# A change to a kernel

A Trainium2 kernel in raw Bass. Each change is traced through the code before it is run; then its result is given, and at the end why.

## The inputs

From the reference program:

~~~python
D_MODEL = 1024
BATCH = 1
SEQ = 1024
DEPTH = 1
D_MIX = D_MODEL
D_RWKV = D_MIX // 2
D_CONV = D_MIX - D_RWKV
HEAD_DIM = 64
N_RWKV_HEADS = D_RWKV // HEAD_DIM
N_CONV_GROUPS = D_CONV // HEAD_DIM
W_LORA = 32
A_LORA = 32
V_LORA = 32
G_LORA = 96
CONV_WIDTH = 31
FFN_CONV_WIDTH = 3
D_FF = 2816
GLU_COLS = 2 * D_CONV
RWKV_COLS = 3 * D_RWKV + W_LORA + A_LORA + G_LORA
COLS_FIRST = GLU_COLS + RWKV_COLS
COLS_REST = COLS_FIRST + V_LORA
RMS_EPS = 1e-6
LN_EPS = 1e-5
GN_EPS = 64e-5
CHUNK = 64
N_META = 16
PAD = CHUNK - N_META
A_KDIM = 128
A_HEADS = D_MODEL // A_KDIM
A_FDIM = A_HEADS * A_KDIM
A_WIDTH = D_MODEL // 2
A_VDIM = A_WIDTH // A_HEADS
POOL_WINDOWS = (2, 4, 8, 16)
B_GROUPS = 4
B_WIDTH = D_MODEL // 2
B_GDIM = B_WIDTH // B_GROUPS
N_BRANCH = 2
SPLITS = (A_FDIM, 2 * A_FDIM, 2 * A_FDIM + A_WIDTH, 2 * A_FDIM + 2 * A_WIDTH,
          2 * A_FDIM + 2 * A_WIDTH + B_WIDTH, 2 * A_FDIM + 2 * A_WIDTH + B_WIDTH + D_MODEL)
CONV_W = 3
EPS = 1e-6
def setup_inputs(seed=0):
    out = dict(first_inputs(seed))
    for name, value in second_inputs(seed + 1).items():
        if name != "x":
            out[name + "_2"] = value
    return out
def setup_inputs(seed=0):
    import zlib
    import numpy as np
    out = dict(_drawn_inputs(seed))
    spreads = {}
    factors = {'decay_up': 3.453,
     'lnx_b': 8.0,
     'cconv_b': 4.359,
     'cln_b': 8.0,
     'ffn_conv_b': 6.46,
     'meta_tokens_2': 4.113,
     'lb_logits_2': 3.359,
     'norm1_g_2': 2.817,
     'b_f_2': 8.0,
     'head_norm_g_2': 5.998,
     'conv_b_2': 64.0,
     'pool_scale_2': 2.812,
     'norm2_g_2': 8.0}
    for name, (base, spread) in spreads.items():
        noise = np.random.default_rng([zlib.crc32(name.encode()), seed]).standard_normal(out[name].shape)
        drawn = base * np.exp(spread * noise) if base else spread * noise
        out[name] = __import__('jax').numpy.asarray(drawn.astype(out[name].dtype))
    for name, factor in factors.items():
        out[name] = (out[name] * factor).astype(out[name].dtype)
    return out
~~~

## The kernel

This version passes the check below. Parts that the changes do not touch are left out, as marked.

~~~python
import itertools
from collections import namedtuple
from contextlib import ExitStack
import concourse.bass as bass
from concourse import mybir
import numpy as np
ALU = mybir.AluOpType
ACT = mybir.ActivationFunctionType
AX = mybir.AxisListType
F32 = mybir.dt.float32
F32R = mybir.dt.float32r
P = 128
T = 1024
D = 1024
KD = D // P
NT = T // P
# ... lines 17 to 24 left out
H = 8
# ... lines 26 to 50 left out
PIECES, FIRST, ROWS = param_rows()
# ... lines 52 to 80 left out
        self.sem, self.names, self.before, self.turn, self.next = sem, list(names), list(names), len(names), 0
    def order(self, names):
        self.before, self.names = self.names, list(names)
    def fill(self, eng, j, names):
        assert self.next == len(names)
        self.skip(eng, j, self.turn - len(names))
    def start(self, eng):
        eng.sem_inc(self.sem, self.turn)
    def skip(self, eng, j, n):
        eng.wait_ge(self.sem, (j + 1) * self.turn + self.next)
        eng.sem_inc(self.sem, n)
        self.next = (self.next + n) % self.turn
    def by(self, instruction, name):
        assert self.names[self.next] == name, (self.names[self.next], name)
        self.next = (self.next + 1) % self.turn
        instruction.then_inc(self.sem, 1)
    def wait(self, eng, j, name, back=0):
        names = self.before if back else self.names
        eng.wait_ge(self.sem, (j + 1 - back) * self.turn + names.index(name) + 1)
# ... lines 100 to 113 left out
class Scope:
    used = []
    def __init__(self, nc, tag, side="left", at=None):
        self.nc, self.tag, self.side, self.at, self.ctx = nc, tag, side, at, ExitStack()
# ... lines 118 to 121 left out
    def sb(self, name, shape, dt=F32):
        if self.at is None:
            return self.ctx.enter_context(self.nc.sbuf_tensor(f"{self.tag}_{name}", shape, dt, side=self.side))
# ... lines 125 to 127 left out
    def ps(self, name, shape, dt=F32):
        return self.ctx.enter_context(self.nc.psum_tensor(f"{self.tag}_{name}", shape, dt))
# ... lines 130 to 299 left out
        self.raw = s.sb("w_raw", [P, KD, P])
# ... lines 301 to 303 left out
        self.landed = [s.sem(f"w_landed{e}") for e in range(2)]
# ... lines 305 to 311 left out
    def load(self, sp, n, slot, src, first=False):
# ... lines 313 to 317 left out
    def split_hi(self, nc, act, n, turn, slot, m=P, first=False):
        act.wait_ge(self.landed[slot], 16 * (turn + 1))
        if not first:
            act.wait_ge(self.product_ready, n - 1)
        nc.scalar.activation(self.hi[:, slot, :, 0:m], self.raw_of(n, m), ACT.Copy).then_inc(
            self.hi_ready, 1)
    def split_lo(self, eng, tensor_tensor, n, slot, m=P):
        eng.wait_ge(self.hi_ready, n + 1)
        tensor_tensor(self.lo[:, slot, :, 0:m], self.raw_of(n, m),
                                self.hi[:, slot, :, 0:m], ALU.subtract).then_inc(self.lo_ready, 1)
# ... lines 328 to 335 left out
def first_projections(nc, ins, table, col_mu, col_landed, hi, lo, c, rkv, low, conv, projected, quarter0):
# ... lines 337 to 342 left out
    with Scope(nc, "proj1", at=WEIGHTS1) as s:
# ... lines 344 to 393 left out
        def scalar(act):
# ... lines 395 to 407 left out
            def seed(f):
                act.wait_ge(st.psum_free, 2 * f + 2)
                column, bias = FIRST["cconv_w"] + f, FIRST["cconv_b"] + f
                nc.scalar.activation(conv[:, f, :], c[:, f, 0:T], ACT.Identity, scale=table[:, column:column + 1],
                                     bias=table[:, bias:bias + 1]).then_inc(projected.seeded, 1)
# ... lines 413 to 428 left out
        def vector(dve):
            def split_lo(n):
                st.split_lo(dve, nc.vector.tensor_tensor, n, n % 2, rows(n))
            def shift(n):
                kind, j, m = order[n - GLU]
                dst = rkv[:, j, :] if kind == "rkv" else low[0:m, j, :]
                column = j if kind == "rkv" else 12 + j
# ... lines 436 to 444 left out
            taps = first_taps(nc, dve, table, c, conv, projected)
# ... lines 446 to 468 left out
def first_taps(nc, dve, table, c, conv, projected):
    todo = iter([(f, t) for f in range(4) for t in range(min(f, 1), CONVW)])
    def taps(n):
        for f, t in itertools.islice(todo, n):
            column = FIRST["cconv_w"] + 4 * t + f
            if t == 0:
                bias = FIRST["cconv_b"] + f
# ... lines 476 to 484 left out
RAWS = 3
EARLY = 4
# ... lines 487 to 521 left out
def early_wout_buffers(nc, w, hi, lo, rkv, conv):
    def at(offset, name, dt=F32R):
        return Scope(nc, "wout1", at=offset).sb(name, [P, D], dt)
    raw = [at(offset, f"raw{e}", F32) for e, offset in enumerate(WOUT1_SLOTS[2 * EARLY:])]
# ... lines 526 to 530 left out
def recurrence1(nc, ins, consts, table, ident, rkv, low, c, conv, projected, wout):
    place = quarter_pieces()
    CONSTS_LANDED = 16 * 8
    with Scope(nc, "rec1") as s:
# ... lines 535 to 553 left out
        slots = [WEIGHTS1 + n * KD * P * 4 for n in range(7)]
        lba, xt, lm1, xx, lm0, kk, tt = (at(slots[n]).sb(name, shape) for n, (name, shape) in enumerate((
# ... lines 556 to 731 left out
        def scalar_pieces(act):
# ... lines 733 to 760 left out
            def key_scale(q):
# ... lines 762 to 766 left out
                for pair in range(PAIRS):
                    last = activation(kf[:, pair_cols(pair)], a[:, pair_cols(pair)], ACT.Identity, scale=col("k_a", pair),
                                      bias=keep[:, pair:pair + 1])
# ... lines 770 to 816 left out
            def gains(q):
                for h in range(2):
                    await_taken(act, f"yx{h}", q)
                    for pair in (2 * h, 2 * h + 1):
                        last = activation(sqd[:, pair_cols(pair)], sqd[:, pair_cols(pair)], ACT.Identity,
                                          scale=col("lnx_g", pair), bias=col("lnx_b", pair))
# ... lines 823 to 1568 left out
def project_and_norm(nc, tag, w, hi, lo, x, ident, gain, x_src, following, post_gain=None, x_dst=None,
# ... lines 1570 to 1575 left out
    with Scope(nc, tag, at=WOUT1_REST if early else STAGE) as s:
        if mixed:
# ... lines 1578 to 1580 left out
            raw = [raws.sb(f"raw{e}", [P, D]) for e in range(RAWS)]
            normed = Scope(nc, tag, at=WOUT2_NORMED).sb("normed", [P, 2, D])
            s.at = WOUT2_REST
        else:
            w_hi, w_lo = ([t[order.index(k)][:] for k in range(KD)] for t in (early.w_hi, early.w_lo))
            raw = early.raw
# ... lines 1587 to 1636 left out
        def sync(sp):
            if mixed:
                sp.wait_ge(mixed.o_lo_ready, KD // 2)
            for n in range(done + RAWS if early else 0, KD):
                if n >= RAWS:
                    sp.wait_ge(w_lo_ready, n - RAWS + 1 - done)
                sp.dma_start(raw[n % RAWS][:], w[order[n] * P:(order[n] + 1) * P, :]).then_inc(raw_landed[n % RAWS], 16)
# ... lines 1644 to 1671 left out
        def gpsimd(pool):
            for n in range(done, KD):
# ... lines 1674 to 1679 left out
                nc.gpsimd.tensor_tensor(w_lo[k], raw[n % RAWS][:], w_hi[k], ALU.subtract).then_inc(w_lo_ready, 1)
# ... lines 1681 to 1750 left out
        def scalar(act):
            def statistics(i, src, scratch, col, sums_sem, std_sem):
# ... lines 1753 to 1756 left out
                nc.scalar.activation(std[0:m, col:col + 1], sums[0:m, col:col + 1], ACT.Sqrt, scale=1.0 / D,
                                     bias=eps[0:m, :]).then_inc(std_sem, 1)
# ... lines 1759 to 1789 left out
        def vector(dve):
# ... lines 1791 to 1796 left out
            def split(i):
                dve.wait_ge(hi_ready, i + 1)
                vec.tensor_tensor(lo[:, :, columns(i)], turned_of(i)[:, :, 0:rows(i)], hi[:, :, columns(i)].bitcast(F32),
                                  ALU.subtract).then_inc(lo_ready, 1)
# ... lines 1801 to 1803 left out
            if early:
                for n, k in enumerate(order[done:]):
                    dve.wait_ge(src_hi_ready, n + 1)
                    vec.tensor_tensor(lo[:, k, :], early.sources[k], hi[:, k, :].bitcast(F32), ALU.subtract).then_inc(
# ... lines 1808 to 1851 left out
def feed_forward(nc, tag, ins, table, ident, hi, lo, f, second, post_gain, out_dst, x_src=None, gain=None, meta_src=None,
# ... lines 1853 to 1855 left out
    taps, bias = (FIRST["conv_w_2"], FIRST["conv_b_2"]) if second else (FIRST["ffn_conv_w"], FIRST["ffn_conv_b"])
    wide = F1 // P if second else 2 * F1 // P
    groups = F1 // P
    c0 = META if second else 0
    ctx = 2 if second else 0
    func = ACT.Silu if second else ACT.Gelu_apprx_tanh
    half = KD // 2
    DOWN = [f"down{t}" for t in range(2 * NT)]
# ... lines 1864 to 1876 stand in the diff
        low = Scope(nc, tag, at=LOW)
        r03 = slot.sb("r03", [P, 2, half, P])
# ... lines 1879 to 1882 left out
        S1 = low.sb("S1", [P, half, P])[:]
# ... lines 1884 to 1888 left out
        hid_hi, hid_lo = (s.sb(n, [P, 2, T], F32R) for n in ("hid_hi", "hid_lo"))
        y = s.sb("y", [P, 3 * SPAN] if second else [P, 2, T])
        ug, uu = s.sb("ug", [P, ctx + T]), s.sb("uu", [P, T])
# ... lines 1892 to 1894 left out
        R11, R12, R21, R22 = r03[:, 0], r03[:, 1], r12[:, 0], r12[:, 1]
        slots = [(w03[0][:, 0], w03[1][:, 0]), (w12[0][:, 0], w12[1][:, 0]), (w12[0][:, 1], w12[1][:, 1]),
                 (w03[0][:, 1], w03[1][:, 1])]
        y0 = y[:, 0:T] if second else y[:, 0, :]
        staged = uu[:] if second else y[:, 1, :]
# ... lines 1900 to 1905 left out
        d_raw, xbuf = room[:, 0:2, last_half], room[:, 2, last_half]
# ... lines 1907 to 1910 left out
        bank_b, bank_c = out[1][:, 0, :], out[0][:, 2 if second else 1, :]
# ... lines 1912 to 1931 left out
        late_turned = [] if second else [acc[:, b:b + 2, :].rearrange("p a b -> p (a b)").rearrange("p (k m) -> p k m", k=KD)
                                         for b in (2, 0)]
# ... lines 1934 to 1939 stand in the diff
        hid20 = [T2_[:, e].rearrange("p k m -> p (k m)").rearrange("p (a b) -> p a b", a=2) for e in range(2)]
        last_w = [t[:, e].rearrange("p k m -> p (k m)").rearrange("p (a b) -> p a b", a=2)
# ... lines 1942 to 1945 left out
        spare = ug[:, 0:D]
        normed = y
        landed = {n: s.sem(f"landed{n}") for n in ("11", "12", "21", "22")}
# ... lines 1949 to 1952 left out
        A = Made(s.sem("scalar_made"), act_names)
        V = Made(s.sem("vector_made"), dve_names)
        M = Made(s.sem("tensor_made"), pe_names)
        G = Made(s.sem("pool_made"), pool_names)
# ... lines 1957 to 1965 left out
        if second:
            drained, stored = s.sem("drained"), s.sem("stored")
        else:
            drained, stored, x_ready, lo_ready = join.drained, join.stored, join.x_ready, join.lo_ready
# ... lines 1970 to 1975 left out
        def orders(act_order, pool_order, pe_order, dve_order):
            for made, names in ((A, act_order), (G, pool_order), (M, pe_order), (V, dve_order)):
                made.order(names)
        def turns(eng, turn):
            orders(act_first, pool_first, pe_names, dve_names)
            orders(act_names, pool_names, pe_names, dve_names)
            turn(1, 1, True, first=True)
            orders(act_names, pool_names, pe_names, dve_names)
            turn(2, 0, True)
            with eng.Fori(0, (ALONE - 2) // 2) as h:
# ... lines 1986 to 1991 stand in the diff
        def new_columns(n):
            return slice(META + (n - 1) * P, META + n * P) if n else slice(0, META)
        def new_rows(n):
            return P if n else META
        def load_block(sp, g, name):
            c, k0, dst = {"11": (0, 0, R11), "12": (0, 512, R12), "21": (F1, 0, R21), "22": (F1, 512, R22)}[name]
            sp.dma_start(dst, up[k0:k0 + 512, bass.ds(g * P + c, P)].rearrange("(k p) m -> p k m", p=P)).then_inc(
                landed[name], 16)
# ... lines 2000 to 2009 left out
        def sync(sp):
            def turn(g, par, has_down, first=False, last=False):
# ... lines 2012 to 2015 left out
                if has_down:
                    G.wait(sp, j, "dlo")
                    sp.sem_inc(cleared, 1)
                    load_down(sp, g)
                if not last:
# ... lines 2021 to 2034 stand in the diff
            load_block(sp, 1, "11")
            load_block(sp, 1, "12")
# ... lines 2037 to 2039 left out
            orders(act_first, pool_first, pe_names, dve_names)
            G.wait(sp, 0, "S4")
# ... lines 2042 to 2051 stand in the diff
            sp.wait_ge(last_lo_ready, 2)
            load_last(sp, LAST)
            M.wait(sp, j, "P4")
# ... lines 2055 to 2073 left out
        def plain_split_lo(pool, n):
# ... lines 2075 to 2078 left out
            w, raw = plain_operands(n)
            nc.gpsimd.tensor_tensor(w[1][:], raw[:], w[0][:], ALU.subtract).then_inc(plain_lo, 1)
# ... lines 2081 to 2100 left out
        def t_split_lo(eng, tensor_tensor, t, name, sem):
            eng.wait_ge(t_hi_ready, HI_ORDER.index((t, name)) + 1)
            tensor_tensor(t_part(t, name, 1), t_raw_of(t, name), t_part(t, name, 0).bitcast(F32), ALU.subtract).then_inc(
# ... lines 2104 to 2137 left out
        def gpsimd(pool):
            tt = nc.gpsimd.tensor_tensor
            def split_lo(j, name, slot_, raw, back=0):
                A.wait(pool, j, f"hi_{name}")
                G.by(tt(slots[slot_][1], raw, slots[slot_][0], ALU.subtract), f"lo_{name}")
            def next_group(g, j):
                split_lo(j, "P2", 3, R12)
                pool.wait_ge(landed["21"], (g + 2) * 16)
                pool.wait_ge(landed["22"], (g + 2) * 16)
                G.by(tt(S1, R21, R22, ALU.add), "S1")
                pool.wait_ge(landed["11"], (g + 2) * 16)
                G.wait(pool, j, "S1")
                G.by(tt(R21, R11, R21, ALU.subtract), "S3")
                split_lo(j, "P1", 0, R11)
                G.wait(pool, j, "lo_P1")
# ... lines 2153 to 2170 stand in the diff
            plain_split_lo(pool, 1)
            for t, name in POOL_LO[4:7]:
                t_split_lo(pool, tt, t, name, t_pool_lo)
            pool.wait_ge(t_pool_lo, 7)
            orders(act_first, pool_first, pe_names, dve_names)
            G.start(pool)
            G.skip(pool, 0, 4)
            split_lo(0, "P1", 0, R11)
            for block in ("21", "22", "11"):
                pool.wait_ge(landed[block], 2 * 16)
            G.by(tt(S1, R21, R22, ALU.add), "S1")
            G.wait(pool, 0, "S1")
# ... lines 2183 to 2188 left out
            G.wait(pool, 0, "lo_P2")
            G.by(tt(R12, R12, R11, ALU.subtract), "S4")
            turns(pool, turn)
            for n in range(4):
                pool.wait_ge(last_hi_ready, n + 1)
                if n % 2:
                    tt(last_w[n][:, 1, :], r12_flat, last_w[n][:, 0, :], ALU.subtract).then_inc(last_lo_ready, 1)
                else:
                    tt(last_w[n][:, 1, :].rearrange("p (a b) -> p a b", a=2), d_raw,
                       last_w[n][:, 0, :].rearrange("p (a b) -> p a b", a=2), ALU.subtract).then_inc(last_lo_ready, 1)
# ... lines 2199 to 2228 left out
        def tensor(pe):
# ... lines 2230 to 2245 left out
            def down_tile(par, t):
                i, h = t // 2, t % 2
                for part, (a, b) in enumerate(((hid_hi, d_hi), (hid_lo, d_hi), (hid_hi, d_lo))):
                    mm = nc.tensor.matmul(accs[t % len(accs)], a[:, par, i * P:(i + 1) * P], b[:, h, :],
                                          start=part == 0, stop=part == 2)
                return mm
            def turn(g, par, has_down, first=False, last=False):
# ... lines 2253 to 2259 stand in the diff
                        if first:
                            pe.wait_ge(plain_hid_lo, 1)
                        else:
                            V.wait(pe, j, "hid_lo")
                    for t in range(4 * chunk, 4 * chunk + 4):
                        if t >= len(accs):
                            V.wait(pe, j, f"down{t - len(accs)}")
                        elif t == 0:
                            V.wait(pe, j, DOWN[-1], back=1)
                        M.by(down_tile(1 - par, t), f"down{t}")
                G.wait(pe, j, "lo_P1", back=1)
                A.wait(pe, j, "c11", back=1)
# ... lines 2272 to 2274 left out
                G.wait(pe, j, "lo_P6", back=1)
                V.wait(pe, j, "c21", back=1)
# ... lines 2277 to 2280 left out
                G.wait(pe, j, "lo_P5", back=1)
                V.wait(pe, j, "c12", back=1)
                if first:
                    wait_block(pe, "T1")
                M.by(block_product(2, block_t(T1), [bank_c], True), "P5")
                G.wait(pe, j, "lo_P2", back=1)
                A.wait(pe, j, "x")
                M.by(gate_product(3, half, False), "P2")
                downs(0)
                G.wait(pe, j, "lo_P7")
                V.wait(pe, j, "u2")
                if first:
# ... lines 2293 to 2322 stand in the diff
                if n >= 2:
                    pe.wait_ge(lo_ready, n - 1)
# ... lines 2325 to 2329 left out
            M.start(pe)
# ... lines 2331 to 2335 left out
            orders(act_first, pool_first, pe_names, dve_names)
            M.skip(pe, 0, len(pe_names))
            turns(pe, turn)
            j = turn_of(LAST)
            for k in range(4):
                pe.wait_ge(last_lo_ready, k + 1)
                if k == 3:
# ... lines 2343 to 2350 stand in the diff
            if second:
                V.wait(pe, j, "c21")
# ... lines 2353 to 2360 stand in the diff
                last_product(i)
                turn_tile(i - 1)
            pe.wait_ge(drained, NT - 1)
# ... lines 2364 to 2370 left out
        def plain_split_hi(act, n):
            for name in (("21", "22") if n % 2 else ("11", "12")):
                act.wait_ge(landed[name], 16 * (n // 2 + 1))
            if n:
                act.wait_ge(t_pool_lo, 2)
            w, raw = plain_operands(n)
            nc.scalar.activation(w[0][:], raw[:], ACT.Copy).then_inc(plain_hi, 1)
        def first_hi(act):
            plain_split_hi(act, 0)
        def scalar(act):
            activation = nc.scalar.activation
            def column(g, at, e):
                return table[:, bass.ds(g + (at + e * (F1 // P)), 1)]
            def statistics(n, src, scratch, col, sums_sem, std_sem):
# ... lines 2385 to 2387 left out
                activation(std[0:m, col:col + 1], sums[0:m, col:col + 1], ACT.Sqrt, scale=1.0 / D,
                           bias=eps[0:m, :]).then_inc(std_sem, 1)
            def post_statistics(i):
                act.wait_ge(drained, i + 1)
# ... lines 2392 to 2395 left out
            def split_tile(n):
                act.wait_ge(turned_ready, n + 1)
                activation(new_hi[:, :, new_columns(n)], turned[(n + 1) % 2][:, :, 0:new_rows(n)], ACT.Copy).then_inc(
                    hi_ready, 1)
            def plain_conv(n):
# ... lines 2401 to 2410 left out
                activation(dst, src, ACT.Identity, scale=column(g, taps + 2 * wide, e), bias=column(g, bias, e)).then_inc(
# ... lines 2412 to 2416 left out
            def plain_hidden_hi(g):
# ... lines 2418 to 2422 left out
                activation(hid_hi[:, g % 2, :], staged, ACT.Copy).then_inc(plain_hid_hi, 1)
            def last_split(n):
                if n % 2:
                    act.wait_ge(last_landed, 16 * (n // 2 + 1))
                    src = r12_flat
                else:
                    act.wait_ge(d_landed, 16 * (LAST - 2 + n // 2))
                    src = d_raw
                dst = last_w[n][:, 0, :]
                activation(dst if n % 2 else dst.rearrange("p (a b) -> p a b", a=2), src, ACT.Copy).then_inc(
                    last_hi_ready, 1)
            def turn(g, par, has_down, first=False, last=False):
                j = turn_of(g)
                def split_hi(name, slot_, raw):
                    A.by(activation(slots[slot_][0], raw, ACT.Copy), f"hi_{name}")
                if has_down:
# ... lines 2439 to 2446 stand in the diff
                M.wait(act, j, "P1")
                G.wait(act, j, "S3", back=1)
                split_hi("P7", 0, R21)
                if first:
                    A.skip(act, j, 1)
                else:
                    V.wait(act, j, "hid")
                    M.wait(act, j, "P6")
                    dst = hid20[0][:, 0, :] if last else hid_hi[:, 1 - par, :]
                    A.by(activation(dst, staged, ACT.Copy), "hid_hi")
                M.wait(act, j, "P6")
                G.wait(act, j, "S4", back=1)
                split_hi("P3", 1, R12)
                M.wait(act, j, "P5")
                act.wait_ge(landed["22"], (g + 1) * 16)
                split_hi("P4", 2, R22)
                if last:
                    last_split(0)
                M.wait(act, j, "P2")
                V.wait(act, j, "tapgb", back=1)
                if first:
                    act.wait_ge(t_dve_lo, len(DVE_LO))
                if second:
                    activation(ug[:, 0:2], flat[0][:, 0:2], ACT.Copy)
# ... lines 2471 to 2508 stand in the diff
                t_split_hi(act, t, name)
            act.wait_ge(t_pool_lo, 6)
# ... lines 2511 to 2514 left out
            orders(act_first, pool_first, pe_names, dve_names)
            A.start(act)
            A.skip(act, 0, 7)
            for name, slot_, raw, block in (("P1", 0, R11, "11"), ("P2", 3, R12, "12")):
                act.wait_ge(landed[block], 2 * 16)
# ... lines 2520 to 2526 left out
            G.wait(act, 0, "S2")
# ... lines 2528 to 2530 left out
            A.skip(act, 0, 2 if second else 3)
# ... lines 2532 to 2536 left out
            j = turn_of(LAST)
            if not second:
# ... lines 2539 to 2547 stand in the diff
                return
            split_tile(0)
            following.first_hi(act)
# ... lines 2551 to 2560 left out
            for i in range(4, NT):
                post_statistics(i)
                split_tile(i - 1)
                tile_statistics(i)
            split_tile(NT - 1)
            split_tile(NT)
        def vector(dve):
            vec = nc.vector
            def column(g, at, e):
# ... lines 2570 to 2576 stand in the diff
                vec.reciprocal(inv[0:m, col:col + 1], std[0:m, col:col + 1]).then_inc(inv_sem, 1)
                dve.wait_ge(inv_sem, n + 1)
            def scale(i):
# ... lines 2580 to 2594 left out
            def split_tile(n):
                dve.wait_ge(hi_ready, n + 1)
                cols = new_columns(n)
                vec.tensor_tensor(new_lo[:, :, cols], turned[(n + 1) % 2][:, :, 0:new_rows(n)], new_hi[:, :, cols].bitcast(F32),
                                  ALU.subtract).then_inc(lo_ready, 1)
# ... lines 2600 to 2616 left out
            def plain_hidden(g):
                dve.wait_ge(plain_g, g + 1)
                if second:
# ... lines 2620 to 2624 left out
                    vec.tensor_tensor(staged[:, at:T], flat[1][:, at:T], y[:, 2 * SPAN:3 * SPAN], ALU.mult).then_inc(
# ... lines 2626 to 2628 left out
                else:
                    dve.wait_ge(plain_tap, 2 * g + 2)
                    vec.tensor_tensor(staged, staged, y[:, 0, :], ALU.mult).then_inc(plain_hid, 1)
            def plain_hidden_lo(g):
                dve.wait_ge(plain_hid_hi, g + 1)
                vec.tensor_tensor(hid_lo[:, g % 2, :], staged, hid_hi[:, g % 2, :].bitcast(F32), ALU.subtract).then_inc(
                    plain_hid_lo, 1)
            def add_down(t):
                dst = f[:, t // 2, (t % 2) * 512:(t % 2) * 512 + 512]
# ... lines 2638 to 2646 stand in the diff
                        V.by(add_down(t), f"down{t}")
                def tap(dst, src, e, back, name):
                    at = taps + (2 - back) * wide
                    if second:
                        V.by(vec.scalar_tensor_tensor(dst, src[:, 2 - back:2 - back + T], column(g, at, e), dst, ALU.mult,
                                                      ALU.add), name)
                    else:
                        V.by(vec.scalar_tensor_tensor(dst[:, back:T], src[:, 0:T - back], column(g, at, e), dst[:, back:T],
# ... lines 2655 to 2657 left out
                else:
                    A.wait(dve, j, "gelu", back=1)
                    V.wait(dve, j, "c21" if second else "tapub", back=1)
                    V.by(vec.tensor_tensor(staged, staged, y0, ALU.mult), "hid")
                M.wait(dve, j, "P6")
                A.wait(dve, j, "x")
                late = ug[:, ctx + 512:ctx + T]
                if first:
                    dve.wait_ge(t_dve_lo, len(DVE_LO))
                V.by(vec.tensor_tensor(late, bank_b, xbuf, ALU.add), "u2")
                if first:
                    V.skip(dve, j, 1)
                else:
                    A.wait(dve, j, "hid_hi")
# ... lines 2672 to 2690 stand in the diff
                downs(9, 10)
# ... lines 2692 to 2699 stand in the diff
                    tap(staged, uu, 1, 1, "tapua")
                downs(14)
                if not second:
# ... lines 2703 to 2708 stand in the diff
            V.skip(dve, 0, len(dve_names))
            for t, name in DVE_LO[0:4]:
                t_split_lo(dve, vec.tensor_tensor, t, name, t_dve_lo)
# ... lines 2712 to 2727 left out
            A.wait(dve, j, "gelu")
            V.wait(dve, j, "c21" if second else "tapub")
            vec.tensor_tensor(staged, staged, y0, ALU.mult).then_inc(last_hid, 1)
# ... lines 2731 to 2734 left out
            vec.tensor_tensor(hid20[1][:, 1, :], staged, hid20[1][:, 0, :].bitcast(F32), ALU.subtract).then_inc(
# ... lines 2736 to 2742 left out
            split_tile(0)
            last_drain(0)
            last_drain(1)
            scale(0)
            residual(0)
            scale(1)
            residual(1)
            normalise(1)
# ... lines 2751 to 2761 stand in the diff
            split_tile(NT)
    beginning = FirstUp(first_load, second_load, first_hi, first_lo, first_dense, second_dense, early_hi, early_lo,
                        token_sums, summed, t_step, late_turned)
# ... lines 2765 to 2770 left out
UNITS = 4
UNIT = 2 * P
# ... lines 2773 to 2811 left out
def mixer2(nc, ins, consts, table, ident, hi, lo, proj, oa, ob, join, branch):
    w = ins["w_in_2"][0]
    place = mixer_pieces()
    slots = H * UNITS
# ... lines 2816 to 2818 left out
    with Scope(nc, "mix2", at=STAGE) as s:
        slot = Scope(nc, "mix2", at=SLOT)
        raw = slot.sb("raw", [P, KD, P])
        kt = s.sb("kt", [P, 2, 2, P])
        S = s.sb("S", [P, 2, N])
# ... lines 2824 to 2840 left out
        wide = UNIT + TAIL2
# ... lines 2842 to 2911 left out
        def load_raw(sp, n):
            blk = BLOCKS2[n]
            sp.dma_start(raw[:], w[:, blk * P:(blk + 1) * P].rearrange("(k p) m -> p k m", p=P)).then_inc(raw_landed, 16)
# ... lines 2915 to 2934 left out
        def gpsimd(pool):
            tt = nc.gpsimd.tensor_tensor
            def weight_lo(n):
                pool.wait_ge(hi_ready, n + 1)
                tt(w_lo[n % 2][:], raw[:], w_hi[n % 2][:], ALU.subtract).then_inc(lo_ready, 1)
            def distances(u, l):
# ... lines 2941 to 2953 left out
                tt(d4[:, :, 1, :], a4[:, :, 1, :], ref, ALU.subtract).then_inc(d_ready, 1)
# ... lines 2955 to 2989 left out
        def scalar(act):
# ... lines 2991 to 3032 left out
            def activate_head(h):
                await_block_taken(act, FS + h)
                await_block_taken(act, QS + h)
                activation(sf[:, h % 2, :], sf[:, h % 2, :], ACT.Sigmoid,
                           bias=table[:, FIRST["b_f_2"] + h:FIRST["b_f_2"] + h + 1])
# ... lines 3038 to 3381 left out
        def tensor(pe):
# ... lines 3383 to 3468 left out
            def sums_of(j):
# ... lines 3470 to 3532 left out
def branch_buffers(nc):
    def at(offset, name, shape, dt=F32):
        return Scope(nc, "branch", at=offset).sb(name, shape, dt)
    raw = [at(a, f"raw{e}", [P, KD, P]) for e, a in enumerate((108544, 182528))]
# ... lines 3537 to 3542 left out
def branches(nc, ins, buffers, proj, oa_full, mix_hi, mix_lo, s):
    w = [ins["w_branch_a_2"][0], ins["w_branch_b_2"][0]]
    raw, w_hi, w_lo, gates, oa, ob = buffers
# ... lines 3546 to 3615 left out
        vec = nc.vector
# ... lines 3617 to 3647 left out
        second = [blk2.sb(n, [P, KD, T2P], F32R)[:, :, 0:T2] for n in ("hi", "lo")]
# ... lines 3649 to 3720 left out
~~~

## The check

Each version is built for the chip and then run in the instruction-level simulator with its race detector on. The run must end, and the outputs must be finite and agree with the reference within bounds. A version can fail by a data race, a semaphore race, a deadlock, NaN or inf, wrong values, a read of memory that it has not written, or a refusal by the build. The simulator fills memory that was never written with NaN and refuses most reads of bytes that still belong to an earlier tile. The race detector takes semaphore waits and drains, with what follows from them, as order. Queue order serves between TensorE's matmuls and transposes, except in the row-tile case below; on another engine it does not order a compute instruction's write after an earlier compute instruction's read, whatever the distance. It also counts as data races, when nothing orders them, two engines on one PSUM bank and 32-partition quadrant, reads included; two matmuls from different row tiles of one tiling mode into one bank and quadrant; and two Pool instructions in which different Q7 cores both read or both write the same 16 partitions, the cores being counted from each operand's start partition. A wait on an engine's compute instruction covers its earlier compute instructions. Most reads of SBUF or PSUM bytes last written under another tensor's name are refused, padding included.

## Change 1, to the kernel above

~~~diff
--- before.py
+++ after.py
@@ -1864,13 +1864,21 @@
     CHUNKS = [DOWN[0:4], DOWN[4:8], DOWN[8:12], DOWN[12:16]]
     act_names = ["dhi", "x", "hi_P7", "hid_hi", "hi_P3", "hi_P4", "c11", "hi_P2", "hi_P1", "hi_P6", "convg", "gelu", "hi_P5"]
     pool_names = ["dlo", "lo_P7", "lo_P3", "lo_P4", "lo_P2", "S1", "S3", "lo_P1", "S2", "S4", "lo_P6", "lo_P5"]
-    dve_names = ["hid", "u2", "hid_lo"] + CHUNKS[0] + ["u3", "c22"] + CHUNKS[1] + ["c12", "down8", "tapga", "down9",
+    dve_names = ["hid", "u2", "hid_lo", "s5"] + CHUNKS[0] + ["c22"] + CHUNKS[1] + ["c12", "down8", "tapga", "down9",
                  "down10", "tapgb", "down11", "c21", "down12", "down13"]
     if second:
         dve_names += ["down14", "down15"]
     else:
         act_names += ["convu"]
         dve_names += ["tapua", "down14", "tapub", "down15"]
+    dve_alone = ["hid", "u2", "hid_lo", "lo_P3", "lo_P4", "s5", "c22", "c12", "c21", "tapga", "tapgb"]
+    act_alone = ["x", "hi_P7", "hid_hi", "hi_P3", "hi_P4", "c11", "hi_P2", "hi_P1", "convg", "hi_P6", "hi_P5"]
+    pool_alone = ["lo_P7", "S1", "S3", "lo_P1", "S2", "lo_P6", "lo_P5", "lo_P2", "S4"]
+    pe_alone = ["P1", "P6", "P5", "P2", "P7", "P3", "P4"]
+    if not second:
+        dve_alone += ["tapua", "tapub"]
+        act_alone += ["convu"]
+    act_alone += ["gelu"]
     pe_names = ["P1", "P6", "P5", "P2"] + CHUNKS[0] + ["P7"] + CHUNKS[1] + ["P3"] + CHUNKS[2] + ["P4"] + CHUNKS[3]
     with Scope(nc, tag, at=STAGE if second else STAGE1) as s:
         slot = Scope(nc, tag, at=SLOT)
@@ -1934,6 +1942,7 @@
         y3 = y[:, 0:3 * SPAN].rearrange("p (a b) -> p a b", a=3) if second else None
         a_main = flat[0][:, 2:1022].rearrange("p (a b) -> p a b", a=2)[:, :, 0:256] if second else bank_a
         sums_at = [acc[:, 0:2, :], out[0][:, 0:2, :], out[1][:, 0:2, :]] if second else [acc[:, 0:2, :], acc[:, 2:4, :]]
+        sums_of = [sums_at[i % 3] if second else out[0][:, 0:2, :] if i == 2 else sums_at[i % 2] for i in range(NT)]
         turned = [o[:, 0:2, :].rearrange("p a b -> p (a b)").rearrange("p (f m) -> p f m", f=KD) for o in out]
         tail = Scope(nc, tag, at=t_at + 4 * D)
         post_gains, xs = tail.sb("post_gains", [P, D])[:], tail.sb("xs", [P, 2, D])
@@ -1986,6 +1995,7 @@
                 turn(2 * h + 3, 1, True)
                 turn(2 * h + 4, 0, True)
             for g in range(ALONE + 1, groups):
+                orders(act_alone, pool_alone, pe_alone, dve_alone)
                 turn(g, g % 2, False, last=g == LAST)
         def turn_of(g):
             return g
@@ -2021,14 +2031,14 @@
                     G.wait(sp, j, "lo_P7")
                     sp.sem_inc(cleared, 1)
                     load_block(sp, g + 1, "21")
-                    G.wait(sp, j, "lo_P3")
+                    (G if has_down else V).wait(sp, j, "lo_P3")
                     sp.sem_inc(cleared, 1)
                     load_block(sp, g + 1, "12")
-                    G.wait(sp, j, "lo_P4")
+                    (G if has_down else V).wait(sp, j, "lo_P4")
                     sp.sem_inc(cleared, 1)
                     load_block(sp, g + 1, "22")
                     if not (isinstance(g, int) and g + 2 > LAST):
-                        G.wait(sp, j, "lo_P6")
+                        G.wait(sp, j, "lo_P6" if has_down else "S4")
                         sp.sem_inc(cleared, 1)
                         load_block(sp, g + 2, "11")
             sp.wait_ge(plain_lo, 1)
@@ -2042,10 +2052,11 @@
             load_block(sp, 2, "11")
             turns(sp, turn)
             j = turn_of(LAST)
-            G.wait(sp, j, "lo_P3")
+            V.wait(sp, j, "lo_P3")
             if following is not None:
                 following.first_load(sp)
-            G.wait(sp, j, "lo_P4")
+            G.wait(sp, j, "lo_P7")
+            V.wait(sp, j, "lo_P4")
             load_last(sp, LAST - 2)
             sp.wait_ge(last_lo_ready, 1)
             load_down(sp, LAST - 1)
@@ -2153,18 +2164,34 @@
                 G.by(tt(R11, S1, R11, ALU.subtract), "S2")
                 G.wait(pool, j, "S2")
                 G.by(tt(R12, R12, R11, ALU.subtract), "S4")
+            def next_group_alone(g, j):
+                pool.wait_ge(landed["21"], (g + 2) * 16)
+                pool.wait_ge(landed["22"], (g + 2) * 16)
+                G.by(tt(S1, R21, R22, ALU.add), "S1")
+                pool.wait_ge(landed["11"], (g + 2) * 16)
+                G.wait(pool, j, "S1")
+                G.by(tt(R21, R11, R21, ALU.subtract), "S3")
+                split_lo(j, "P1", 0, R11)
+                G.wait(pool, j, "lo_P1")
+                G.by(tt(R11, S1, R11, ALU.subtract), "S2")
+                split_lo(j, "P6", 1, R11)
+                split_lo(j, "P5", 2, S1)
+                split_lo(j, "P2", 3, R12)
+                G.wait(pool, j, "lo_P2")
+                G.by(tt(R12, R12, R11, ALU.subtract), "S4")
             def turn(g, par, has_down, first=False, last=False):
                 j = turn_of(g)
                 if has_down:
                     A.wait(pool, j, "dhi")
                     G.by(tt(d_lo, d_raw, d_hi, ALU.subtract), "dlo")
-                else:
-                    G.skip(pool, j, 1)
                 split_lo(j, "P7", 0, R21)
+                if not has_down:
+                    if not last:
+                        next_group_alone(g, j)
+                        G.fill(pool, j, pool_alone)
+                    return
                 split_lo(j, "P3", 1, R12)
                 split_lo(j, "P4", 2, R22)
-                if last:
-                    return
                 next_group(g, j)
                 split_lo(j, "P6", 1, R11)
                 split_lo(j, "P5", 2, S1)
@@ -2253,7 +2280,6 @@
                 j = turn_of(g)
                 def downs(chunk):
                     if not has_down:
-                        M.skip(pe, j, 4)
                         return
                     if chunk == 0:
                         G.wait(pe, j, "dlo")
@@ -2293,30 +2319,34 @@
                     wait_block(pe, "T3")
                 M.by(block_product(0, block_t(T3), [bank_b], False), "P7")
                 downs(1)
-                G.wait(pe, j, "lo_P3")
-                V.wait(pe, j, "c22")
+                if has_down:
+                    G.wait(pe, j, "lo_P3")
+                V.wait(pe, j, "s5")
                 M.by(block_product(1, b22, [bank_c], False), "P3")
                 downs(2)
-                G.wait(pe, j, "lo_P4")
-                V.wait(pe, j, "u3")
+                if has_down:
+                    G.wait(pe, j, "lo_P4")
+                V.wait(pe, j, "c22")
                 if first:
                     wait_block(pe, "T4")
                 M.by(block_product(2, block_t(T4), [bank_b], False), "P4")
                 downs(3)
+                if not has_down and not last:
+                    M.fill(pe, j, pe_alone)
             def last_down(i, ks):
                 for h in range(2):
                     for k in ks:
                         a_hi, a_lo = (hid_hi[:, k], hid_lo[:, k]) if k < 2 else (hid20[k - 2][:, 0], hid20[k - 2][:, 1])
                         w = last_w[k]
                         for part, (a, b) in enumerate(((a_hi, w[:, 0]), (a_lo, w[:, 0]), (a_hi, w[:, 1]))):
-                            mm = nc.tensor.matmul(sums_at[i % len(sums_at)][:, h, :], a[:, i * P:(i + 1) * P],
+                            mm = nc.tensor.matmul(sums_of[i][:, h, :], a[:, i * P:(i + 1) * P],
                                                   b[:, 512 * h:512 * h + 512], start=k == 0 and part == 0,
                                                   stop=k == 3 and part == 2)
                 if ks[-1] == 3:
                     mm.then_inc(product_ready, 1)
             def last_product(i):
-                if i >= len(sums_at):
-                    pe.wait_ge(drained, i + 1 - len(sums_at))
+                if i >= 3:
+                    pe.wait_ge(drained, i - 2 if second else i - 1)
                 last_down(i, range(4))
             def turn_tile(n):
                 pe.wait_ge(normed_ready, n + 1)
@@ -2343,8 +2373,8 @@
                     if not second:
                         turn_tile(0)
                     pe.wait_ge(last_hid_lo, 1)
-                for i in range(2):
-                    if k == 0 and second and i:
+                for i in range(2 if second else 3):
+                    if k == 0 and i == (1 if second else 2):
                         A.wait(pe, j, "c11")
                         V.wait(pe, j, "c12")
                     last_down(i, [k])
@@ -2353,8 +2383,8 @@
                 for i in range(2, NT):
                     last_product(i)
                 return
-            last_product(2)
             last_product(3)
+            pe.wait_ge(drained, 3)
             turn_tile(1)
             turn_tile(2)
             for i in range(4, NT):
@@ -2439,8 +2469,6 @@
                     act.wait_ge(d_landed, g * 16)
                     M.wait(act, j, DOWN[-1], back=1)
                     A.by(activation(d_hi, d_raw, ACT.Copy), "dhi")
-                else:
-                    A.skip(act, j, 1)
                 M.wait(act, j, "P1")
                 V.wait(act, j, "c21", back=1)
                 A.by(activation(xbuf.rearrange("p (a b) -> p a b", a=2) if second else xbuf, a_main, ACT.Copy), "x")
@@ -2471,38 +2499,51 @@
                     A.by(activation(ug[:, 2:514].rearrange("p (a b) -> p a b", a=2), a_main, ACT.Copy), "c11")
                 else:
                     A.by(activation(ug[:, 0:512], a_main, ACT.Copy), "c11")
+                def convolve_gate():
+                    V.wait(act, j, "c12")
+                    V.wait(act, j, "hid")
+                    A.wait(act, j, "c11")
+                    A.by(activation(y0, ug[:, ctx:ctx + T], ACT.Identity, scale=column(g, taps + 2 * wide, 0),
+                                    bias=column(g, bias, 0)), "convg")
+                def activate():
+                    V.wait(act, j, "tapgb")
+                    A.by(activation(y0, y0, func), "gelu")
+                def convolve_up():
+                    if not second:
+                        V.wait(act, j, "c21")
+                        V.wait(act, j, "hid_lo")
+                        A.by(activation(staged, uu[:], ACT.Identity, scale=column(g, taps + 2 * wide, 1),
+                                        bias=column(g, bias, 1)), "convu")
                 if last:
-                    A.skip(act, j, 3)
                     last_split(1)
-                else:
-                    act.wait_ge(landed["12"], (g + 2) * 16)
-                    split_hi("P2", 3, R12)
-                    act.wait_ge(landed["11"], (g + 2) * 16)
-                    M.wait(act, j, "P7")
-                    split_hi("P1", 0, R11)
-                    G.wait(act, j, "S2")
-                    M.wait(act, j, "P3")
-                    split_hi("P6", 1, R11)
-                V.wait(act, j, "c12")
-                V.wait(act, j, "hid")
-                A.wait(act, j, "c11")
-                A.by(activation(y0, ug[:, ctx:ctx + T], ACT.Identity, scale=column(g, taps + 2 * wide, 0),
-                                bias=column(g, bias, 0)), "convg")
-                V.wait(act, j, "tapgb")
-                A.by(activation(y0, y0, func), "gelu")
-                if last:
-                    A.skip(act, j, 1)
+                    A.skip(act, j, 2)
+                    convolve_gate()
+                    A.skip(act, j, 2)
                     M.wait(act, j, "P7")
                     last_split(2)
-                else:
-                    G.wait(act, j, "S1")
-                    M.wait(act, j, "P4")
-                    split_hi("P5", 2, S1)
-                if not second:
-                    V.wait(act, j, "c21")
-                    V.wait(act, j, "hid_lo")
-                    A.by(activation(staged, uu[:], ACT.Identity, scale=column(g, taps + 2 * wide, 1),
-                                    bias=column(g, bias, 1)), "convu")
+                    convolve_up()
+                    activate()
+                    return
+                act.wait_ge(landed["12"], (g + 2) * 16)
+                split_hi("P2", 3, R12)
+                act.wait_ge(landed["11"], (g + 2) * 16)
+                M.wait(act, j, "P7")
+                split_hi("P1", 0, R11)
+                if not has_down:
+                    convolve_gate()
+                G.wait(act, j, "S2")
+                M.wait(act, j, "P3")
+                split_hi("P6", 1, R11)
+                if has_down:
+                    convolve_gate()
+                    activate()
+                G.wait(act, j, "S1")
+                M.wait(act, j, "P4")
+                split_hi("P5", 2, S1)
+                convolve_up()
+                if not has_down:
+                    activate()
+                    A.fill(act, j, act_alone)
             for t, name in HI_ORDER[4:6]:
                 t_split_hi(act, t, name)
             for t, name in HI_ORDER[6:8]:
@@ -2539,9 +2580,9 @@
                 act.wait_ge(meta_landed, 16)
                 V.wait(act, j, "tapgb")
                 statistics(0, meta, ug[0:META, 0:D], 0, sums_ready, std_ready)
+            last_split(3)
             act.wait_ge(last_hid, 1)
             activation(hid20[1][:, 0, :], staged, ACT.Copy).then_inc(last_hid_hi, 1)
-            last_split(3)
             if second:
                 for i in range(NT):
                     post_statistics(i)
@@ -2570,7 +2611,7 @@
                 return table[:, bass.ds(g + (at + e * (F1 // P)), 1)]
             def last_drain(i):
                 dve.wait_ge(product_ready, i + 1)
-                vec.tensor_tensor(f[:, i, :], sums_at[i % len(sums_at)].rearrange("p a b -> p (a b)"), f[:, i, :],
+                vec.tensor_tensor(f[:, i, :], sums_of[i].rearrange("p a b -> p (a b)"), f[:, i, :],
                                   ALU.add).then_inc(drained, 1)
             def inverse(n, m, col, std_sem, inv_sem):
                 dve.wait_ge(std_sem, n + 1)
@@ -2638,9 +2679,14 @@
                 return vec.tensor_tensor(dst, accs[t % len(accs)], dst, ALU.add)
             def turn(g, par, has_down, first=False, last=False):
                 j = turn_of(g)
+                def alone_lo(name, slot_, raw):
+                    A.wait(dve, j, f"hi_{name}")
+                    V.by(vec.tensor_tensor(slots[slot_][1], raw, slots[slot_][0].bitcast(F32), ALU.subtract), f"lo_{name}")
+                def sum_21():
+                    M.wait(dve, j, "P4")
+                    V.by(vec.tensor_tensor(uu[:, 0:512], bank_b, xbuf, ALU.add), "c21")
                 def downs(*ts):
                     if not has_down:
-                        V.skip(dve, j, len(ts))
                         return
                     for t in ts:
                         M.wait(dve, j, f"down{t}")
@@ -2672,19 +2718,25 @@
                     hh, hl = ((hid20[0][:, 0, :], hid20[0][:, 1, :]) if last else
                               (hid_hi[:, 1 - par, :], hid_lo[:, 1 - par, :]))
                     V.by(vec.tensor_tensor(hl, staged, hh.bitcast(F32), ALU.subtract), "hid_lo")
-                downs(0, 1, 2, 3)
-                M.wait(dve, j, "P7")
+                if not has_down:
+                    alone_lo("P3", 1, R12)
+                    alone_lo("P4", 2, R22)
+                M.wait(dve, j, "P5")
                 if second and first:
                     dve.wait_ge(plain_hid_lo, 1)
                     dve.wait_ge(plain_hid_hi, 1)
                 elif second:
                     V.wait(dve, j, "hid_lo")
-                V.by(vec.tensor_tensor(uu[:, 512:T], bank_b, xbuf, ALU.add), "u3")
-                V.wait(dve, j, "u3")
-                V.by(vec.tensor_tensor(uu[:, 512:T], bank_c, uu[:, 512:T], ALU.add), "c22")
+                V.by(vec.tensor_tensor(uu[:, 512:T], bank_c, xbuf, ALU.add), "s5")
+                downs(0, 1, 2, 3)
+                M.wait(dve, j, "P7")
+                V.wait(dve, j, "s5")
+                V.by(vec.tensor_tensor(uu[:, 512:T], bank_b, uu[:, 512:T], ALU.add), "c22")
                 downs(4, 5, 6, 7)
                 M.wait(dve, j, "P3")
                 V.by(vec.tensor_tensor(late, bank_c, late, ALU.add), "c12")
+                if not has_down:
+                    sum_21()
                 downs(8)
                 A.wait(dve, j, "convg")
                 tap(y0, ug, 0, 1, "tapga")
@@ -2692,8 +2744,8 @@
                 V.wait(dve, j, "tapga")
                 tap(y0, ug, 0, 2, "tapgb")
                 downs(11)
-                M.wait(dve, j, "P4")
-                V.by(vec.tensor_tensor(uu[:, 0:512], bank_b, xbuf, ALU.add), "c21")
+                if has_down:
+                    sum_21()
                 downs(12, 13)
                 if not second:
                     A.wait(dve, j, "convu")
@@ -2703,6 +2755,8 @@
                     V.wait(dve, j, "tapua")
                     tap(staged, uu, 1, 2, "tapub")
                 downs(15)
+                if not has_down and not last:
+                    V.fill(dve, j, dve_alone)
             vec.memset(eps[:], RMS_EPS).then_inc(eps_ready, 1)
             V.start(dve)
             orders(act_first, pool_first, pe_names, dve_names)
@@ -2751,11 +2805,13 @@
             for i in range(2, NT):
                 last_drain(i)
                 normalise(i)
+                if i == NT - 1:
+                    split_tile(i - 1)
                 scale(i)
                 if i == 3:
                     split_tile(1)
                 residual(i)
-                if i >= 3:
+                if 3 <= i < NT - 1:
                     split_tile(i - 1)
             normalise(NT)
             split_tile(NT - 1)
~~~

### Trace

1. Hunks in order.
- Name lists: `u3` becomes `s5`, and `*_alone` lists are added.
- `sums_of`: non-second tile 2 goes to `out[0][:, 0:2]`.
- `turns`: alone orders are set per turn.
- Sync: V waits for lo_P3/lo_P4, and S4 before the "11" load.
- Pool: `next_group_alone`, then `fill`.
- PE: P3 waits `s5`, P4 waits `c22`; `fill`; three tiles in the non-second k loop; new `drained` waits.
- ACT: convg, gelu and convu are reordered, and last_split(3) is earlier.
- DVE: new `alone_lo`, `s5`, early `c21`, `fill`, and an earlier split_tile(6).

2. Do the counts close? `turn` stays the full length. Pool has 12 names. Its alone code issues lo_P7, S1, S3, lo_P1, S2, lo_P6, lo_P5, lo_P2, S4, which is 9 in list order, and fill adds 3. PE has 23 against 7, so fill adds 16. DVE has 25/26 against 11/13: hid, u2, hid_lo, lo_P3, lo_P4, s5, c22, c12, c21, tapga, tapgb (tapua, tapub) is the code order. ACT has 13/14 against 12/13, so fill adds 1. In the last turn ACT issues x, hi_P7, hid_hi, hi_P3, hi_P4, c11, skip 2, convg, skip 2, (convu), gelu, which matches. `fill` waits for its own earlier increments before sem_inc, so no increment passes another.

3. Do `back=1` waits resolve at the change of order? F1 = 2816 gives 22 groups and LAST 21. The last product needs four hidden groups, 18 to 21, so turns 19, 20 and 21 are alone. In turn 19 `before` is the full list; in 20 and 21 it is the alone list. Every back name (c21, tapgb, tapub, gelu, S3, S4, lo_P1/6/5/2, c11, c12) is in both. DOWN[-1] is only waited for under has_down.

4. Arithmetic of the banks. P6 is in bank_b; P5 starts bank_c. `s5` = P5 + P1 after P5, while PE writes bank_c again only in P3, which waits for s5. `c22` = bank_b (P6+P7) + s5; P4 into bank_b waits for c22. `c12` = (P5+P3) + (P1+P6). `c21` = bank_b + x after P4. These are the old sums. Next turn's P6 waits for c21 and P5 for c12. No PE write meets a DVE read.

5. Could c12 read `late` unseen from u2? The removed V.wait on u3 covered u2; the new `V.wait(dve, j, "s5")` also comes after u2. Closed.

6. s5 writes uu[512:T] earlier than u3 did. Second: it waits for hid_lo, which waited for A hid_hi, so both readers of staged are done; the first turn waits for plain_hid_lo and plain_hid_hi. Non-second: the start-of-turn wait on tapub back covers the DVE readers, and tapua had waited for convu.

7. c21 now precedes tapgb in alone turns. x waits only for c21 back, so does u2 overwrite ug under the previous tapgb, a DVE read? `A.wait(dve, j, "gelu", back=1)` precedes it, and gelu waited for tapgb. ACT's c11 has its own tapgb back wait. Closed on both engines.

8. Pool S1 write against the previous lo_P5 read of S1, both on Pool: the old cover came through lo_P4. Now S1 follows lo_P7, whose chain is hi_P7, P1, S3, and lacks lo_P5. However `pool.wait_ge(landed["22"], (g + 2) * 16)` needs the load issued after V lo_P4; that waited for A hi_P4, that for M P5, and PE waited for `G lo_P5 back`. ACT's old hi_P5 precedes hi_P7. The race closes through the DMA.

9. DVE alone_lo writes slots[1][1] and slots[2][1]. hi_P3 waited for P6 and hi_P4 for P5, the readers of those slots. R12 comes from S4, seen through hi_P3. P3 waits for s5 and P4 for c22, both after lo_P3/lo_P4 in DVE order. Shapes are [P, 4, P] throughout, SBUF, legal for VectorE.

10. Raw blocks. "21" loads after G lo_P7, "12" after V lo_P3, "22" after V lo_P4. "11" for g+2 (g = 19 only) loads after S4, the last reader of R11, with lo_P6 and hi_P6 before it. In Pool, S2 overwrites R11 after lo_P1, and S4 overwrites R12 after lo_P2. In the last turn load_last gets both G lo_P7 and V lo_P4; first_load gets V lo_P3, behind which stand hi_P3 and S4 back. The body of load_last is left out; R21 and R22 are both covered.

11. Is there a cycle in an alone turn? PE P1, P6, P5 and P2 need only the previous turn and x. hi_P7 gives lo_P7, then P7. hi_P3/hi_P4 give the DVE los, then s5, then P3; c22, then P4. V lo_P3 releases load 12 and hi_P2; P7 releases hi_P1; c12 (from P3) releases convg. S2 needs hi_P1 only, so hi_P6 follows; P4 releases hi_P5. lo_P2 comes last and its hi is earlier. No back edge appears.

12. Hidden slots: turn 19 writes hid_hi[0], turn 20 hid_hi[1], turn 21 hid20[0]. hid_hi[1] was read by turn 18's downs, and ACT waits for P6 of turn 20, behind them. Closed.

13. Last product, non-second: k = 0 puts tile 2 into out[0][0:2] after A c11 and V c12, the last readers of bank_a and bank_c. turn_tile(0) goes to turned[1], another pair. turn_tile(1) writes out[0], and `pe.wait_ge(drained, 3)` holds it until tile 2 is out. Tile 3 waits for drained 2 (tile 1, same banks), tile 4 for 3 (tile 0 needed), tile 5 for 4 (tile 3), tile 6 for 5 (tile 4). Second: i-2 is the old figure. Per the Trainium skill on PSUM, a starting matmul clears its whole bank on the written quadrants; each h half has a bank of its own, so the interleaved groups do not clear each other.

14. Does drained 3 stall? DVE needs product_ready 3, raised in the k loop, and last_drain(2) directly follows normalise(1), which turn_tile(1) needed anyway. The hidden ACT lines therefore get no new dependence.

15. split_tile(6) before scale(7): ACT split_tile(6) follows post_statistics(7), which needs drained 8, already given by last_drain(7). PE turn_tile(6) needs lo_ready 5 and normed_ready 7, both earlier. It closes.

16. last_split(3) before last_hid: it needs load_last(LAST), which needs last_lo_ready 2, Pool's n = 1, ACT's last_split(1). None needs last_hid. P7 was already waited for.

17. Forecast: nothing found stays open. The riskiest access is Pool's S1 write after lo_P5, closed by `pool.wait_ge(landed["22"], (g + 2) * 16)`; next is tile 2 in out[0], closed by `pe.wait_ge(drained, 3)`. A pass is expected.

Verdict before the run: it passes the check (chance of passing: 86 in 100).

### Result

The version passed the check. It also gave the right result on a Trainium2 chip.

## Why change 1 passed

A near version failed with a data race:

~~~text
RaceCondition: Single-core race (core 0)
WRITE(ffn1_r12_7134) without proper synchronization with prior op READ(ffn1_r12_7134) which is Pool instruction #329, but this WRITE is only synchronized with Pool instructions through #328. The current op is SDMA packets on HWDGE queue of SP (qSPDynamicHW) engines 0,1,2,3,4,5,6,7,8,9,10,11,12,13,14,15 (#196 on engine 0).
Prior Instruction I-7819 :  PL TensorTensor wait:S[ffn1_scalar_made]>=310 out=[dt.float32r@ffn1_w03l_7131_set:[[1024, 128], [1, 512]]] in=[dt.float32@ffn1_r12_7134_set:[[1024, 128], [1, 512]], dt.float32r@ffn1_w03h_7130_set:[[1024, 128], [1, 512]]] op=AluOpType.subtract  update:S[ffn1_pool_made]++1
[cut]
~~~

From that version to this one:

~~~diff
--- before.py
+++ after.py
@@ -2056,4 +2056,5 @@
             if following is not None:
                 following.first_load(sp)
+            G.wait(sp, j, "lo_P7")
             V.wait(sp, j, "lo_P4")
             load_last(sp, LAST - 2)
~~~

The change moves `lo_P3` and `lo_P4` from Pool to DVE in the turns without downs. Before, `G.wait(sp, j, "lo_P4")` ahead of `load_last(sp, LAST - 2)` also covered `lo_P7`, because a wait on an engine's compute instruction covers its earlier compute instructions. `V.wait(sp, j, "lo_P4")` carries no such cover. DVE's chain reaches Pool through `hi_P3` and its wait on the previous turn's `S4`, and `lo_P7` of the last turn comes after that `S4`.

The near version lacks only `G.wait(sp, j, "lo_P7")`. Its message pins the reader. The out is `ffn1_w03l` and the in is `ffn1_r12`, which fits `split_lo(j, "P7", 0, R21)` with `R21` equal to `r12[:, 0]`. The wait `ffn1_scalar_made` >= 310 is (21 + 1) * 14 + 2, `hi_P7` in turn 21. SP's DMA into `r12` was ordered only through Pool #328, likely the `S4` of turn 20, while `lo_P7` is #329.

The added wait puts #329 before the DMA. In the earlier turns `G.wait(sp, j, "lo_P7")` already stands before the "21" load. The rule comes from the check's text and the message. The Trainium skill on DMA agrees that a semaphore wait has to sit on the issuing sequencer before dispatch.

The trace in hindsight. The forecast was right. Step 10 decided it: it gives `load_last` both G `lo_P7` and V `lo_P4`. Step 17 ranked the `S1` write after `lo_P5` and tile 2 in `out[0]` as riskiest; the near run shows that the thin place was `lo_P7` before `load_last`.

Step 2 is false in "DVE has 25/26": `dve_names` holds 23 names, plus 2 for the second or 4 for the first, so 25/27. Its fills still close, since `fill` computes the difference.

Step 10 rested on the left-out body of `load_last`; the message now shows a DMA write into `r12`. Step 3 took 21 for `LAST` unseen; 310 supports it. Step 14's words on hidden ACT lines were a guess, which the pass fits. Step 11 is false in "S2 needs hi_P1 only": `S2` reads `S1` and stands behind the waits on `landed["21"]`, `landed["22"]` and `landed["11"]`. None of those loads waits for `S2` of the same turn, so there is still no cycle.

To carry over. When an instruction that a DMA issuer waits on moves to another engine, list the earlier instructions of the old engine that the wait also covered, and check that each reader of the DMA's destination still has a wait, the last turn's special loads included.
